# A change to a kernel

A Trainium2 kernel in raw Bass. Each change is traced through the code before it is run; then its result is given, and at the end why.

## The inputs

From the reference program:

~~~python
D_MODEL = 1024
BATCH = 1
SEQ = 1024
DEPTH = 1
N_HEADS_A = 16
N_KV_A = 2
HEAD_DIM_A = 64
GROUP_A = N_HEADS_A // N_KV_A
CMP_BLOCK = 32
CMP_STRIDE = 16
CMP_HIDDEN = 128
SEL_BLOCK = 64
SEL_TOPK = 16
WINDOW = 512
Q_BLOCK = 128
N_HEADS_R = 4
KEY_DIM_R = 128
VAL_DIM_R = 256
RET_CHUNK = 128
D_FF = ((8 * D_MODEL + 767) // 768) * 256
ROPE_THETA = 10000.0
EPS = 1e-6
NEG = -1e30
BIG = 1e9
W_Q_A = N_HEADS_A * HEAD_DIM_A
W_KV_A = 3 * 2 * N_KV_A * HEAD_DIM_A
W_G_A = 3 * N_HEADS_A
W_Q_R = N_HEADS_R * KEY_DIM_R
W_K_R = N_HEADS_R * KEY_DIM_R
W_V_R = N_HEADS_R * VAL_DIM_R
W_G_R = N_HEADS_R * VAL_DIM_R
W_MERGE = 2 * D_MODEL
IN_WIDTHS = (W_Q_A, W_KV_A, W_G_A, W_Q_R, W_K_R, W_V_R, W_G_R, W_MERGE)
IN_SPLITS = tuple(int(v) for v in np.cumsum(IN_WIDTHS)[:-1])
N_IN = sum(IN_WIDTHS)
kernel_name = "nsa_retention_gated_hybrid_block"
_drawn_inputs = setup_inputs
def setup_inputs(seed: int = 0) -> dict:
    key = jax.random.key(seed)
    ks = jax.random.split(key, 20)
    f32 = jnp.float32
    L = DEPTH
    nrm = lambda k, shape, s: jax.random.normal(k, shape, f32) * s
    gain = lambda k: 1.0 + 0.1 * jax.random.normal(k, (L, D_MODEL), f32)
    cmp_in = CMP_BLOCK * HEAD_DIM_A
    return {
        "x": jax.random.normal(ks[0], (BATCH, SEQ, D_MODEL), f32),
        "g_pre_mix": gain(ks[1]),
        "w_in": nrm(ks[2], (L, D_MODEL, N_IN), D_MODEL ** -0.5),
        "cmp_pos_k": nrm(ks[3], (L, CMP_BLOCK, HEAD_DIM_A), 0.1),
        "cmp_w1_k": nrm(ks[4], (L, cmp_in, CMP_HIDDEN), cmp_in ** -0.5),
        "cmp_w2_k": nrm(ks[5], (L, CMP_HIDDEN, HEAD_DIM_A), CMP_HIDDEN ** -0.5),
        "cmp_pos_v": nrm(ks[6], (L, CMP_BLOCK, HEAD_DIM_A), 0.1),
        "cmp_w1_v": nrm(ks[7], (L, cmp_in, CMP_HIDDEN), cmp_in ** -0.5),
        "cmp_w2_v": nrm(ks[8], (L, CMP_HIDDEN, HEAD_DIM_A), CMP_HIDDEN ** -0.5),
        "w_branch_a": nrm(ks[9], (L, N_HEADS_A * HEAD_DIM_A, D_MODEL), (N_HEADS_A * HEAD_DIM_A) ** -0.5),
        "w_branch_b": nrm(ks[10], (L, N_HEADS_R * VAL_DIM_R, D_MODEL), (N_HEADS_R * VAL_DIM_R) ** -0.5),
        "w_out": nrm(ks[11], (L, D_MODEL, D_MODEL), D_MODEL ** -0.5),
        "g_post_mix": gain(ks[12]),
        "g_pre_ffn": gain(ks[13]),
        "w_ffn_gate": nrm(ks[14], (L, D_MODEL, D_FF), D_MODEL ** -0.5),
        "w_ffn_up": nrm(ks[15], (L, D_MODEL, D_FF), D_MODEL ** -0.5),
        "w_ffn_down": nrm(ks[16], (L, D_FF, D_MODEL), D_FF ** -0.5),
        "g_post_ffn": gain(ks[17]),
    }
def setup_inputs(seed=0):
    import zlib
    import numpy as np
    out = dict(_drawn_inputs(seed))
    spreads = {}
    factors = {'cmp_pos_k': 8.0}
    for name, (base, spread) in spreads.items():
        noise = np.random.default_rng([zlib.crc32(name.encode()), seed]).standard_normal(out[name].shape)
        drawn = base * np.exp(spread * noise) if base else spread * noise
        out[name] = __import__('jax').numpy.asarray(drawn.astype(out[name].dtype))
    for name, factor in factors.items():
        out[name] = (out[name] * factor).astype(out[name].dtype)
    return out
~~~

## The kernel

This version passes the check below. Parts that the changes do not touch are left out, as marked.

~~~python
from contextlib import ExitStack
import concourse.bass as bass
from concourse import mybir
F32 = mybir.dt.float32
FR = mybir.dt.float32r
ALU = mybir.AluOpType
ACT = mybir.ActivationFunctionType
AX = mybir.AxisListType
P = 128
S = 1024
D = 1024
KC = D // P
SC = S // P
HALF = 512
DH = 64
KV = 2
NCMP = 64
RH = 4
DV = 256
FF = 2816 // P
EPS = 1e-6
ATT_SCALE = DH ** -0.5
RET_SCALE = 128 ** -0.5
PAIRS = 8
B_RET = 6
B_KV = RH * B_RET
B_Q0 = B_KV + 4
B_VG = B_Q0 + 1
B_PAIR = B_VG + 4
B_WB = B_PAIR + 3 * PAIRS
B_WA = B_WB + KC
B_WO = B_WA + KC
B_FFN = B_WO + KC
N_BLOCKS = B_FFN + 3 * FF
def groups_of(qi):
    sel = [("sel", kb, kb * P) for kb in range(qi + 1)]
    lo = max(0, qi - 4)
    win = [("win", kb, (kb - lo) * P) for kb in range(lo, qi + 1)] + [("cmp", None, 5 * P)]
    return [sel[a:a + 4] for a in range(0, len(sel), 4)] + [win[a:a + 4] for a in range(0, len(win), 4)]
def layer(nc, x_d, wst_d, norm_d, rope_a_d, rope_r_d, ret_d, mask_d, w1_d, pos_d, w2k_d, w2v_d, out_d):
    yr_d = nc.dram_tensor("y_ret_T", (KC, P, S), F32).ap()
    ya_d = nc.dram_tensor("y_att_T", (KC, P, S), F32).ap()
    ml_d = nc.dram_tensor("merge_logits_T", (2 * KC, P, S), F32).ap()
    with ExitStack() as ctx:
        def sem(name):
            return ctx.enter_context(nc.semaphore(name))
        def tile(scope, name, shape, dt=F32):
            return scope.enter_context(nc.sbuf_tensor(name, [P, *shape], dt))
        XH = tile(ctx, "act_hi", [KC, S], FR)
        XL = tile(ctx, "act_lo", [KC, S], FR)
# ... lines 51 to 60 left out
        ps = ctx.enter_context(nc.psum_tensor("ps", [P, 8, HALF], F32))
# ... lines 62 to 76 left out
        vh = tile(scr, "ret_v_hi", [SC, DV], FR)
        vl = tile(scr, "ret_v_lo", [SC, DV], FR)
        knh = tile(scr, "ret_kdec_hi", [SC, P], FR)
        knl = tile(scr, "ret_kdec_lo", [SC, P], FR)
        silu_g = tile(scr, "ret_silu_g", [2, S])
        ro = tile(scr, "ret_out", [SC, DV])
        ry = tile(scr, "ret_y_T", [2, S])
        hc = tile(scr, "ret_decays", [P + 4])
        im = tile(scr, "ret_inner", [2, P])
        imh = tile(scr, "ret_inner_hi", [2, P], FR)
        iml = tile(scr, "ret_inner_lo", [2, P], FR)
        R = tile(scr, "ret_state", [DV])
        Rh = tile(scr, "ret_state_hi", [2, DV], FR)
        Rl = tile(scr, "ret_state_lo", [2, DV], FR)
        t2 = tile(scr, "ret_cross", [2, DV])
        bst = tile(scr, "ret_bn", [SC, 6])
        mv = tile(scr, "ret_mean_var", [SC, 2])
        ve = tile(scr, "ret_var_eps", [SC])
        rsd = tile(scr, "ret_std", [SC])
        rrs = tile(scr, "ret_rstd", [SC])
        scr.close()
        sca = ExitStack()
        acos = tile(sca, "att_cos", [S])
        asin = tile(sca, "att_sin", [S])
        kk = tile(sca, "keys_hi_twice", [2, KV, S], FR)
        kl = tile(sca, "keys_lo", [2, S], FR)
        V = tile(sca, "values", [SC, 2 * KV, 2, DH], FR)
        kch = tile(sca, "cmp_keys_hi", [KV, NCMP], FR)
        kcl = tile(sca, "cmp_keys_lo", [KV, NCMP], FR)
        vc = tile(sca, "cmp_values", [KV, 2, DH], FR)
        gates = tile(sca, "gates", [SC, 48])
        qhi = tile(sca, "q_hi", [S], FR)
        qlo = tile(sca, "q_lo", [S], FR)
        maskr = tile(sca, "masks_r", [2 * P + SC * NCMP + 1], FR)
        identr = tile(sca, "ident_r", [P], FR)
        qst = [tile(sca, "q_even_pair", [2, S], FR)]
        scf = ExitStack()
        fraw = tile(scf, "kv_raw", [2, S])
        fswp = tile(scf, "kv_swapped", [S])
        POS0 = S + 16
        kcs = tile(scf, "cmp_in_k", [KV, POS0 + 32])
        vcs = tile(scf, "cmp_in_v", [KV, POS0 + 32])
        w1 = tile(scf, "cmp_w1", [2, 16, P])
        w2k = tile(scf, "cmp_w2_k_twice", [P])
        w2v = tile(scf, "cmp_w2_v", [DH])
        pos = tile(scf, "cmp_pos", [2, 16])
        hb = tile(scf, "cmp_bias", [2])
        hid = fswp[:, 0:2 * P].rearrange("p (t n) -> p t n", t=2)
        scf.close()
        raw = tile(sca, "q_raw", [S])
        swp = qlo[:].bitcast(F32)
        Ps = tile(sca, "probs_sel", [2, S])
        Pw = tile(sca, "probs_win_cmp", [2, 6 * P])
        qst.append(tile(sca, "q_odd_pair", [2, S], FR))
        PTh = tile(sca, "probs_T_hi", [3, HALF], FR)
        PTl = tile(sca, "probs_T_lo", [3, HALF], FR)
        fm = tile(sca, "merge_half", [HALF])
        yT = tile(sca, "att_y_T", [S])
        yn = tile(sca, "att_y", [2, P])
        og = tile(sca, "att_gated", [3, 2 * DH])
        mx = tile(sca, "row_max", [2, 3])
        nm = tile(sca, "neg_max", [2, 3])
        ls = tile(sca, "row_sum", [2, 3])
        lm = tile(sca, "row_sum_held", [2, 3])
        li = tile(sca, "row_sum_inv", [2, 3])
        rg = tile(sca, "row_weight", [2, 3])
        sca.close()
        scm = ExitStack()
        x2 = tile(scm, "x_mid", [SC, D])
        ring2 = tile(scm, "loaded_rows", [2, S])
        mt = tile(scm, "merge_gate", [2, S])
        scm1 = ExitStack()
        YH = tile(scm1, "mix_hi", [KC, S], FR)
        YL = tile(scm1, "mix_lo", [KC, S], FR)
        tmp = tile(scm1, "branch_gated", [S])
        scm1.close()
        xn2 = tile(scm, "x_mid_normed", [2, D])
        sg = tile(scm, "silu_gate", [S])
        ff = tile(scm, "ffn_hidden", [S])
        FH = tile(scm, "ffn_hidden_hi", [2, S], FR)
        FL = tile(scm, "ffn_hidden_lo", [2, S], FR)
        acc = tile(scm, "ffn_out", [SC, D])
        gc = tile(scm, "g_post_ffn", [D])
        scm.close()
        chunk_loaded = [sem(f"chunk_loaded{i}") for i in range(SC)]
        consts_loaded = sem("consts_loaded")
        ret_consts_loaded = sem("ret_consts_loaded")
        att_consts_loaded = sem("att_consts_loaded")
        block_loaded = [sem("block_loaded0"), sem("block_loaded1")]
        block_hi = sem("block_hi")
        block_split = sem("block_split")
        blocks_multiplied = sem("blocks_multiplied")
        zero_set = sem("zero_set")
        dve_passed = sem("dve_passed")
        block = ctx.enter_context(nc.Block())
        def matmul3(out, wh_, wl_, xh_, xl_, first, last):
            nc.tensor.matmul(out, wh_, xh_, start=first, stop=False)
            nc.tensor.matmul(out, wh_, xl_, start=False, stop=False)
            return nc.tensor.matmul(out, wl_, xh_, start=False, stop=last)
        def t_job(pe, slot, n, xh, xl, bank, k_ready=None):
            pe.wait_ge(block_split, n)
            for k in range(KC):
                if k_ready is not None:
                    pe.wait_ge(k_ready, k + 1)
                w_h, w_l = wh[:, slot, k * P:(k + 1) * P], wl[:, slot, k * P:(k + 1) * P]
                for w, x in ((w_h, xh), (w_h, xl), (w_l, xh)):
                    for half in range(2):
                        mm = nc.tensor.matmul(ps[:, bank + half, :], w, x[:, k, half * HALF:(half + 1) * HALF],
                                              start=(k == 0 and w is w_h and x is xh),
                                              stop=(k == KC - 1 and w is w_l))
            mm.then_inc(blocks_multiplied, 1)
        s1_sq, s1_ms, s1_rms, s1_rstd = sem("s1_sq"), sem("s1_ms"), sem("s1_rms"), sem("s1_rstd")
        s1_xn, s1_tr, s1_hi, s1_lo = sem("s1_xn"), sem("s1_tr"), sem("s1_hi"), sem("s1_lo")
        def turned_hi_act(act, t, hi, tr, hi_sem, bank0=0):
            s, g = divmod(t, 2)
            act.wait_ge(tr, t + 1)
            nc.scalar.activation(hi[:, 4 * g:4 * g + 4, s * P:(s + 1) * P],
                                 ps[:, bank0 + t % 4, :].rearrange("p (k n) -> p k n", k=4), ACT.Copy).then_inc(hi_sem, 1)
        def norm_lo(dve, s, hi, lo, hi_sem, lo_sem, bank0=0):
            for g in range(2):
                t = 2 * s + g
                dve.wait_ge(hi_sem, t + 1)
                at = (slice(None), slice(4 * g, 4 * g + 4), slice(s * P, (s + 1) * P))
                nc.vector.tensor_tensor(lo[at], ps[:, bank0 + t % 4, :].rearrange("p (k n) -> p k n", k=4),
                                        hi[at].bitcast(F32), ALU.subtract).then_inc(lo_sem, 1)
        def norm_T_pe(pe, rows, xn_sem, tr, lo_sem):
            for s in range(SC):
                pe.wait_ge(xn_sem, s + 1)
                for g in range(2):
                    turned_pe(pe, 2 * s + g, rows, tr, lo_sem)
        def turned_pe(pe, t, rows, tr, lo_sem, bank0=0):
            s, g = divmod(t, 2)
            if t >= 4:
                pe.wait_ge(lo_sem, t - 3)
            for k in range(4):
                mm = nc.tensor.transpose(ps[:, bank0 + t % 4, k * P:(k + 1) * P],
                                         rows[:, s % 2, (4 * g + k) * P:(4 * g + k + 1) * P], ident[:])
            mm.then_inc(tr, 1)
        def group_ms_dve(dve, g, size, sq_sem, ms_sem):
            at = slice(size * g, size * (g + 1))
            dve.wait_ge(sq_sem, size * (g + 1))
            nc.vector.tensor_scalar(ms[:, at], ss[:, at], 1.0 / D, EPS, ALU.mult, ALU.add).then_inc(ms_sem, 1)
        def group_rms_act(act, g, size, ms_sem, rms_sem):
            at = slice(size * g, size * (g + 1))
            act.wait_ge(ms_sem, g + 1)
            nc.scalar.activation(rms[:, at], ms[:, at], ACT.Sqrt).then_inc(rms_sem, 1)
        def group_rstd_dve(dve, g, size, rms_sem, rstd_sem):
            at = slice(size * g, size * (g + 1))
            dve.wait_ge(rms_sem, g + 1)
            nc.vector.reciprocal(rstd[:, at], rms[:, at]).then_inc(rstd_sem, 1)
            dve.wait_ge(rstd_sem, g + 1)
        def square_act(act, rows, s, junk, sq_sem):
            if s >= 1:
                act.wait_ge(sq_sem, s)
            nc.scalar.activation(junk, rows[:, s, :], ACT.Square, accum_out=ss[:, s:s + 1]).then_inc(sq_sem, 1)
        def s1_act(act):
            def turned(g):
                for t in range(4 * g, 4 * g + 4):
                    turned_hi_act(act, t, XH, s1_tr, s1_hi)
            for g in range(4):
                for s in (2 * g, 2 * g + 1):
                    act.wait_ge(chunk_loaded[s], 16)
                    square_act(act, xs, s, sq0[:], s1_sq)
                group_rms_act(act, g, 2, s1_ms, s1_rms)
                if g >= 1:
                    turned(g - 1)
            turned(3)
        def s1_dve(dve):
            group_ms_dve(dve, 0, 2, s1_sq, s1_ms)
            group_rstd_dve(dve, 0, 2, s1_rms, s1_rstd)
            dve.wait_ge(consts_loaded, 32)
            for s in range(SC):
                g = s // 2 + 1
                if s >= 2:
                    dve.wait_ge(s1_tr, 2 * (s - 1))
                nc.vector.scalar_tensor_tensor(out=xn[:, s % 2, :], in0=xs[:, s, :], scalar=rstd[:, s:s + 1],
                                               in1=g0[:], op0=ALU.mult, op1=ALU.mult).then_inc(s1_xn, 1)
                if s >= 2:
                    norm_lo(dve, s - 2, XH, XL, s1_hi, s1_lo)
                if g < 4 and s % 2 == 0:
                    group_ms_dve(dve, g, 2, s1_sq, s1_ms)
                if g < 4 and s % 2 == 1:
                    group_rstd_dve(dve, g, 2, s1_rms, s1_rstd)
            for s in (SC - 2, SC - 1):
                norm_lo(dve, s, XH, XL, s1_hi, s1_lo)
        def s1_pe(pe):
            pe.wait_ge(consts_loaded, 32)
            norm_T_pe(pe, xn, s1_xn, s1_tr, s1_lo)
        r_v_acc, r_v_hi, r_v_lo, r_g_half = sem("r_v_acc"), sem("r_v_hi"), sem("r_v_lo"), sem("r_gate_half")
        r_raw, r_swp, r_rope = sem("r_raw"), sem("r_swp"), sem("r_rope")
        r_rh, r_rl, r_silu = sem("r_rope_hi"), sem("r_rope_lo"), sem("r_silu")
        r_hc = sem("r_decays_loaded")
        r_kt, r_kn_hi, r_kn_lo = sem("r_kt"), sem("r_kn_hi"), sem("r_kn_lo")
        r_inner, r_u, r_o = sem("r_inner"), sem("r_u"), sem("r_o")
        r_im, r_im_hi, r_im_lo = sem("r_im"), sem("r_im_hi"), sem("r_im_lo")
        r_R, r_R_hi, r_R_lo = sem("r_R"), sem("r_R_hi"), sem("r_R_lo")
        r_t2, r_oacc = sem("r_t2"), sem("r_oacc")
        r_bn, r_mv, r_ve, r_std, r_rs = sem("r_bn"), sem("r_mv"), sem("r_ve"), sem("r_std"), sem("r_rs")
        r_xn, r_yt, r_y, r_y_stored = sem("r_xn"), sem("r_yt"), sem("r_y"), sem("r_y_stored")
        decT, dk, dq, dc = hc[:, 0:P], hc[:, P:P + 1], hc[:, P + 1:P + 2], hc[:, P + 2:P + 3]
        GATE_HEAD, GATE_STEP = 48, 6
        assert GATE_HEAD + SC * GATE_STEP == 4 * 24
        GATE_OUT = [max(0, -(-(24 * (j + 1) - GATE_HEAD) // GATE_STEP)) for j in range(4)]
        def values_pe(pe, h):
            for j in range(2):
                pe.wait_ge(block_split, h * B_RET + (j + 1))
                for k4 in range(4):
                    k = 4 * j + k4
                    for s in range(SC):
                        if k == 0 and s == 4 and not (isinstance(h, int) and h == 0):
                            pe.wait_ge(r_oacc, h * 8)
                        at = slice(s % 2 * DV, (s % 2 + 1) * DV)
                        mm = matmul3(ps[:, 4 + s // 2, at], XH[:, k, s * P:(s + 1) * P], XL[:, k, s * P:(s + 1) * P],
                                     wh[:, j, k4 * DV:(k4 + 1) * DV], wl[:, j, k4 * DV:(k4 + 1) * DV],
                                     k == 0 and s % 2 == 0, k == KC - 1 and s % 2 == 1)
                        if k == KC - 1 and s in (1, 3, 5):
                            mm.then_inc(r_v_acc, 1)
                mm.then_inc(blocks_multiplied, 1)
        def values_act(act, h):
            for b in range(4):
                if b < 3:
                    act.wait_ge(r_v_acc, h * 3 + (b + 1))
                else:
                    act.wait_ge(blocks_multiplied, h * B_RET + 2)
                nc.scalar.activation(vh[:, 2 * b:2 * b + 2, :].rearrange("p a n -> p (a n)"), ps[:, 4 + b, :],
                                     ACT.Copy).then_inc(r_v_hi, 1)
        def values_dve(dve, h):
            for b in range(4):
                dve.wait_ge(r_v_hi, h * 4 + (b + 1))
                nc.vector.tensor_tensor(vl[:, 2 * b:2 * b + 2, :].rearrange("p a n -> p (a n)"), ps[:, 4 + b, :],
                                        vh[:, 2 * b:2 * b + 2, :].rearrange("p a n -> p (a n)").bitcast(F32),
                                        ALU.subtract).then_inc(r_v_lo, 1)
        def head_pe(pe, h, last):
            for j in range(2):
                pe.wait_ge(r_v_lo, h * 4 + 2 * (j + 1))
                t_job(pe, j, h * B_RET + (3 + j), XH, XL, 4 + 2 * j)
            pe.wait_ge(r_rope, h * 6 + 3)
            pe.wait_ge(r_y, h * 4 + 4)
            for g in range(2):
                for c in range(4):
                    mm = nc.tensor.transpose(ps[:, 2 + g, c * P:(c + 1) * P],
                                             rraw[:, 1, (4 * g + c) * P:(4 * g + c + 1) * P], ident[:])
                mm.then_inc(r_kt, 1)
            def gates_to(m0, m1):
                for m in range(m0, m1):
                    j, r = divmod(m, 24)
                    (k, pas), half = divmod(r, 3), j % 2
                    if r == 0 and half == 0:
                        pe.wait_ge(block_split, h * B_RET + (5 + j // 2))
                    if r == 0 and j >= 2:
                        pe.wait_ge(r_silu, h * 4 + (j - 1))
                    w = (wl if pas == 2 else wh)[:, j // 2, k * P:(k + 1) * P]
                    x = (XL if pas == 1 else XH)[:, k, half * HALF:(half + 1) * HALF]
                    mm = nc.tensor.matmul(ps[:, half, :], w, x, start=(r == 0), stop=(r == 23))
                    if r == 23:
                        mm.then_inc(blocks_multiplied if half else r_g_half, 1)
            def inner_and_update(c):
                at = slice(c * P, (c + 1) * P)
                if c >= 2:
                    pe.wait_ge(r_im, h * 8 + (c - 1))
                matmul3(ps[:, 2 + c % 2, 0:P], rkh[:, at], rkl[:, at], rqh[:, at], rql[:, at],
                        True, True).then_inc(r_inner, 1)
                if c < SC - 1:
                    if c >= 2:
                        pe.wait_ge(r_R, h * 7 + (c - 1))
                    matmul3(ps[:, 4 + c % 2, 0:DV], knh[:, c, :], knl[:, c, :], vh[:, c, :], vl[:, c, :],
                            True, True).then_inc(r_u, 1)
            gates_to(0, GATE_HEAD)
            pe.wait_ge(r_kn_lo, h * 2 + 2)
            pe.wait_ge(r_rl, h * 2 + 2)
            inner_and_update(0)
            for c in range(SC):
                if c + 1 < SC:
                    inner_and_update(c + 1)
                gates_to(GATE_HEAD + c * GATE_STEP, GATE_HEAD + (c + 1) * GATE_STEP)
                at = slice(c * P, (c + 1) * P)
                if c >= 2:
                    pe.wait_ge(r_oacc, h * 8 + (c - 1))
                if c >= 1:
                    pe.wait_ge(r_R_lo, h * 7 + c)
                    matmul3(ps[:, 6 + c % 2, DV:2 * DV], rqh[:, at], rql[:, at], Rh[:, (c - 1) % 2, :],
                            Rl[:, (c - 1) % 2, :], True, True)
                pe.wait_ge(r_im_lo, h * 8 + (c + 1))
                matmul3(ps[:, 6 + c % 2, 0:DV], imh[:, c % 2, :], iml[:, c % 2, :], vh[:, c, :], vl[:, c, :],
                        True, True).then_inc(r_o, 1)
            pe.wait_ge(r_R, h * 7 + 7)
            if last:
                t_job(pe, 0, B_KV + 1, XH, XL, 4)
                pe.wait_ge(r_oacc, h * 8 + 8)
                t_job(pe, 1, B_KV + 2, XH, XL, 6)
            else:
                values_pe(pe, h + 1)
            pe.wait_ge(r_im, h * 8 + 8)
            pe.wait_ge(r_silu, h * 4 + 4)
            for e in range(2):
                for q in range(2):
                    pe.wait_ge(r_xn, h * 8 + 4 * (q + 1))
                    for c in range(4):
                        mm = nc.tensor.transpose(ps[:, 2 * e + q, c * P:(c + 1) * P],
                                                 ro[:, 4 * q + c, e * P:(e + 1) * P], ident[:])
                    mm.then_inc(r_yt, 1)
        def ret_pe(pe):
            pe.wait_ge(s1_lo, 2 * SC)
            values_pe(pe, 0)
            with pe.Fori(0, RH - 1) as h:
                head_pe(pe, h, False)
            head_pe(pe, RH - 1, True)
        def silu_act(act, h, j):
            if j % 2 == 0:
                act.wait_ge(r_g_half, h * 2 + (j // 2 + 1))
            else:
                act.wait_ge(blocks_multiplied, h * B_RET + (5 + j // 2))
            nc.scalar.activation(silu_g[:, j // 2, j % 2 * HALF:(j % 2 + 1) * HALF], ps[:, j % 2, :],
                                 ACT.Silu).then_inc(r_silu, 1)
        def head_act(act, h, last):
            act.dma_start(hc[:], ret_d[bass.ds(h, 1)].rearrange("a p n -> p (a n)")).then_inc(r_hc, 16)
            for j in range(2):
                act.wait_ge(blocks_multiplied, h * B_RET + (3 + j))
                nc.scalar.activation(rraw[:, 1 - j, :], ps[:, 4 + 2 * j:6 + 2 * j, :].rearrange("p a n -> p (a n)"),
                                     ACT.Copy, scale=1.0 if j == 0 else RET_SCALE).then_inc(r_raw, 1)
                act.wait_ge(r_raw, h * 2 + (j + 1))
                if j == 1:
                    act.wait_ge(r_rope, h * 6 + 3)
                for a in range(2):
                    act.dma_start(rswp[64 * a:64 * a + 64, :], rraw[64 - 64 * a:128 - 64 * a, 1 - j, :])\
                        .then_inc(r_swp, 16)
            nc.scalar.activation(rkh[:], rraw[:, 1, :], ACT.Copy).then_inc(r_rh, 1)
            act.wait_ge(r_hc, h * 16 + 16)
            for g in range(2):
                act.wait_ge(r_kt, h * 2 + (g + 1))
                nc.scalar.activation(knh[:, 4 * g:4 * g + 4, :], ps[:, 2 + g, :].rearrange("p (c n) -> p c n", c=4),
                                     ACT.Copy, scale=dk).then_inc(r_kn_hi, 1)
            act.wait_ge(r_rope, h * 6 + 6)
            nc.scalar.activation(rqh[:], rraw[:, 0, :], ACT.Copy).then_inc(r_rh, 1)
            for c in range(SC):
                act.wait_ge(r_im, h * 8 + (c + 1))
                if c >= 2:
                    act.wait_ge(r_o, h * 8 + (c - 1))
                nc.scalar.activation(imh[:, c % 2, :], im[:, c % 2, :], ACT.Copy).then_inc(r_im_hi, 1)
                if c < SC - 1:
                    act.wait_ge(r_R, h * 7 + (c + 1))
                    if c >= 2:
                        act.wait_ge(r_o, h * 8 + c)
                    nc.scalar.activation(Rh[:, c % 2, :], R[:], ACT.Copy).then_inc(r_R_hi, 1)
                for j in range(4):
                    if GATE_OUT[j] == c:
                        silu_act(act, h, j)
                if c >= 1:
                    act.wait_ge(r_o, h * 8 + (c + 1))
                    if c >= 3:
                        act.wait_ge(r_oacc, h * 8 + (c - 1))
                    nc.scalar.activation(t2[:, c % 2, :], ps[:, 6 + c % 2, DV:2 * DV], ACT.Copy, scale=dq)\
                        .then_inc(r_t2, 1)
            for j in range(4):
                if GATE_OUT[j] >= SC:
                    silu_act(act, h, j)
            act.wait_ge(r_ve, h + 1)
            nc.scalar.activation(rsd[:], ve[:], ACT.Sqrt).then_inc(r_std, 1)
            if not last:
                values_act(act, h + 1)
            act.wait_ge(r_y, h * 4 + 8)
            act.dma_start(yr_d[bass.ds(h * 2, 2)].rearrange("a p n -> p a n"), ry[:]).then_inc(r_y_stored, 16)
        def ret_act(act):
            act.wait_ge(s1_lo, 2 * SC)
            act.dma_start(rcos[:], rope_r_d[0]).then_inc(ret_consts_loaded, 16)
            act.dma_start(rsin[:], rope_r_d[1]).then_inc(ret_consts_loaded, 16)
            values_act(act, 0)
            with act.Fori(0, RH - 1) as h:
                head_act(act, h, False)
            head_act(act, RH - 1, True)
        def head_dve(dve, h, last):
            def rope(j, row):
                dve.wait_ge(r_swp, h * 64 + 32 * (j + 1))
                nc.vector.tensor_tensor(rraw[:, row, :], rraw[:, row, :], rcos[:], ALU.mult).then_inc(r_rope, 1)
                nc.vector.tensor_tensor(rswp[:], rswp[:], rsin[:], ALU.mult).then_inc(r_rope, 1)
                dve.wait_ge(r_rope, h * 6 + (3 * j + 2))
                nc.vector.tensor_tensor(rraw[:, row, :], rraw[:, row, :], rswp[:], ALU.add).then_inc(r_rope, 1)
            rope(0, 1)
            dve.wait_ge(r_rh, h * 2 + 1)
            nc.vector.tensor_tensor(rkl[:], rraw[:, 1, :], rkh[:].bitcast(F32), ALU.subtract).then_inc(r_rl, 1)
            dve.wait_ge(r_hc, h * 16 + 16)
            for g in range(2):
                dve.wait_ge(r_kn_hi, h * 2 + (g + 1))
                nc.vector.scalar_tensor_tensor(
                    out=knl[:, 4 * g:4 * g + 4, :].rearrange("p c n -> p (c n)"), in0=ps[:, 2 + g, :], scalar=dk,
                    in1=knh[:, 4 * g:4 * g + 4, :].rearrange("p c n -> p (c n)").bitcast(F32),
                    op0=ALU.mult, op1=ALU.subtract).then_inc(r_kn_lo, 1)
            rope(1, 0)
            dve.wait_ge(r_rh, h * 2 + 2)
            nc.vector.tensor_tensor(rql[:], rraw[:, 0, :], rqh[:].bitcast(F32), ALU.subtract).then_inc(r_rl, 1)
            for c in range(SC):
                dve.wait_ge(r_inner, h * 8 + (c + 1))
                nc.vector.tensor_tensor(im[:, c % 2, :], ps[:, 2 + c % 2, 0:P], decT, ALU.mult).then_inc(r_im, 1)
                if c < SC - 1:
                    dve.wait_ge(r_u, h * 7 + (c + 1))
                    if c == 0:
                        nc.vector.tensor_copy(R[:], ps[:, 4, 0:DV]).then_inc(r_R, 1)
                    else:
                        nc.vector.scalar_tensor_tensor(out=R[:], in0=R[:], scalar=dc, in1=ps[:, 4 + c % 2, 0:DV],
                                                       op0=ALU.mult, op1=ALU.add).then_inc(r_R, 1)
                dve.wait_ge(r_im_hi, h * 8 + (c + 1))
                nc.vector.tensor_tensor(iml[:, c % 2, :], im[:, c % 2, :], imh[:, c % 2, :].bitcast(F32),
# ... lines 479 to 516 left out
        def ret_dve(dve):
            nc.vector.sem_inc(r_y, 4)
            nc.vector.sem_inc(r_y_stored, 16)
            dve.wait_ge(ret_consts_loaded, 32)
            values_dve(dve, 0)
            with dve.Fori(0, RH - 1) as h:
                head_dve(dve, h, False)
            head_dve(dve, RH - 1, True)
# ... lines 525 to 533 left out
        CMPM = 2 * P
        VALID = CMPM + SC * NCMP
        def bank_of(s):
            return (s + 4) % 8
        def fixed_pe(pe):
# ... lines 539 to 543 left out
            for j in range(4):
                pe.wait_ge(block_split, B_VG + 1 + j)
                for k2 in range(2):
                    k = 2 * j + k2
                    for s in (2, 3, 4, 5, 6, 7, 0, 1):
                        if k == 0 and s in (2, 4, 6):
                            pe.wait_ge(a_raw, s // 2 + 1)
                        if k == 0 and s == 0:
                            pe.wait_ge(fill_out, 1)
                        at = slice(k2 * HALF, k2 * HALF + 304)
# ... lines 554 to 576 left out
        def swap32(act, dst, src, done):
            for a in range(4):
                b = a ^ 1
                act.dma_start(dst[32 * a:32 * a + 32], src[32 * b:32 * b + 32]).then_inc(done, 16)
        def place_cmp(act, dst, src, done):
            for v in range(KV):
                act.dma_start(dst[0:64, v, 0:S], src[64 * v:64 * v + 64, :]).then_inc(done, 16)
                act.dma_start(dst[64:128, v, 0:S - 1], src[64 * v:64 * v + 64, 1:S]).then_inc(done, 16)
        def place_keys(act, br):
            for v in range(KV):
                for a in range(2):
                    act.dma_start(kk[64 * a:64 * a + 64, br, v, :].bitcast(F32), qhi[64 * v:64 * v + 64, :].bitcast(F32)).then_inc(a_kk, 16)
        def two_banks(b):
            return ps[:, b:b + 2, :].rearrange("p a n -> p (a n)")
# ... lines 591 to 657 left out
        def rope_dve(x, y, count):
            nc.vector.tensor_tensor(x, x, acos[:], ALU.mult).then_inc(a_rope, 1)
            nc.vector.tensor_tensor(y, y, asin[:], ALU.mult).then_inc(a_rope, 1)
            nc.vector.wait_ge(a_rope, count + 2)
            nc.vector.tensor_tensor(x, x, y, ALU.add).then_inc(a_rope, 1)
# ... lines 663 to 708 left out
        UNITS = 2 * SC
        GROUPS = [groups_of(u // 2) for u in range(UNITS)]
        GOFF = [sum(len(g) for g in GROUPS[:u]) for u in range(UNITS + 1)]
        NG = GOFF[-1]
        FILL = 3 * 48
        BR = {"cmp": 0, "sel": 1, "win": 2}
        UNIT_OF = [u_ for u_ in range(UNITS) for _ in GROUPS[u_]]
        WIN0 = [len([g_ for g_ in GROUPS[u_] if g_[0][0] == "sel"]) for u_ in range(UNITS)]
        assert NG % 2 == 0
        SHARE = [9 - 1.7 * len(g_) for gs in GROUPS for g_ in gs]
        FILL_TO, FILL_AT = [], []
        for s_ in range(NG):
            last_ = FILL_TO[-1] if s_ else 0
            want_ = int((FILL - 24) * sum(SHARE[:s_ + 1]) / sum(SHARE) + 0.5)
            FILL_TO.append(min(want_, (last_ // 24 + 1) * 24))
            if FILL_TO[-1] % 24 == 0 and FILL_TO[-1] > last_:
                FILL_AT.append(s_)
        assert len(FILL_AT) == 5 and FILL_AT[-1] < NG and FILL_TO[-1] == FILL - 24
        GATED_AT = [GOFF[u_ + 1] + 1 for u_ in range(UNITS)]
        Y_AT = [GOFF[2 * q_ + 2] + 2 for q_ in range(SC)]
        TURNS = []
        for s_ in range(NG):
            TURNS += [("g", s_)] + ([("y", Y_AT.index(s_))] if s_ in Y_AT else [])
        TURNS.append(("y", SC - 1))
        assert len(TURNS) % 2 == 0
        O_BANK, F_BANK, T_BANK = 6, 7, 4
        att_s, att_mx, att_nm, att_exp = sem("att_scores"), sem("att_max"), sem("att_neg_max"), sem("att_exp")
# ... lines 736 to 752 left out
        def scores_pe(pe, n, kv0, u, part):
# ... lines 754 to 757 left out
            def block(out, k_hi, k_lo, masks):
                nc.tensor.matmul(out, q2, k_hi, start=True, stop=False)
                for col, w, m in masks:
                    nc.tensor.matmul(out[:, col:col + w], identr[:], m, start=False, stop=False)
                return nc.tensor.matmul(out, q1, k_lo, start=False, stop=True)
# ... lines 763 to 774 left out
            for g in range((nb + 3) // 4):
                a, b = (lo + 4 * g) * P, (lo + min(nb, 4 * g + 4)) * P
                masks = [(0, P, edge)] if qi >= 4 and g == 0 else []
                if g == (nb - 1) // 4:
                    masks.append(((nb - 1) % 4 * P, P, diag))
# ... lines 780 to 782 left out
        def bank_free(pe, n, turn):
            if turn >= 2:
                kind, i = TURNS[turn - 2]
                if kind == "g":
                    pe.wait_ge(att_lo, n * NG + (i + 1))
                else:
                    pe.wait_ge(att_yc, n * SC + (i + 2))
            if turn == 1:
                pe.wait_ge(att_yc, n * SC + 1)
        def turn_pe(pe, n, s):
            u = UNIT_OF[s]
            group = GROUPS[u][s - GOFF[u]]
            turn = TURNS.index(("g", s))
            pe.wait_ge(att_exp, n * 48 + (3 * u + (1 if group[0][0] == "sel" else 3)))
            bank_free(pe, n, turn)
            for j, (kind, _, col) in enumerate(group):
                probs = Ps if kind == "sel" else Pw
                mm = nc.tensor.transpose(ps[:, T_BANK + turn % 2, j * P:(j + 1) * P],
                                         probs[:, u % 2, col:col + P], ident[:])
            mm.then_inc(att_tr, 1)
        def pv_pe(pe, n, kv, s):
            u = UNIT_OF[s]
            qi, h = divmod(u, 2)
            if s == GOFF[u] and u >= 1:
                pe.wait_ge(att_og, n * UNITS + u)
            pe.wait_ge(att_lo, n * NG + (s + 1))
# ... lines 809 to 818 left out
        def y_pe(pe, n, qi):
            turn = TURNS.index(("y", qi))
            pe.wait_ge(att_y, n * UNITS + (2 * qi + 2))
            bank_free(pe, n, turn)
            nc.tensor.transpose(ps[:, T_BANK + turn % 2, 0:P], yn[:, qi % 2, :], ident[:]).then_inc(att_yt, 1)
# ... lines 824 to 836 left out
                    def fill(m0, m1):
                        fill_pe(pe, n * 3 + B_PAIR, n * 6 + 2, (B_PAIR + 3 * kv) % 2, m0, m1)
# ... lines 839 to 872 left out
        def store_gate_sp(sp, n, blk, half):
            sp.wait_ge(fill_out, n * 6 + (2 * blk + half + 3))
            sp.dma_start(ml_d[bass.ds(n + (KC if blk == 2 else 0), 1), :, half * HALF:(half + 1) * HALF]
                         .rearrange("a p n -> p (a n)"), fm[:]).then_inc(m_stored, 16)
# ... lines 877 to 880 left out
                    def load(j):
                        b = B_PAIR + 3 + 3 * kv + j
                        sp.wait_ge(block_split, i * 6 + (b - 1))
                        sp.dma_start(wraw[:, b % 2, :], wst_d[bass.ds(i * 6 + b, 1)].rearrange("a p n -> p (a n)"))\
                            .then_inc(block_loaded[b % 2], 16)
# ... lines 886 to 901 left out
            def exp(kind, out, src):
                b = BR[kind]
                nc.scalar.activation(out, src, ACT.Exp, bias=nm[:, u % 2, b:b + 1], scale=ATT_SCALE,
                                     accum_out=ls[:, u % 2, b:b + 1]).then_inc(att_exp, 1)
# ... lines 906 to 913 left out
        def hi_act(act, n, s):
            u = UNIT_OF[s]
            w = len(GROUPS[u][s - GOFF[u]]) * P
            act.wait_ge(att_tr, n * NG + (s + 1))
            if s >= 3:
                act.wait_ge(att_pv, n * NG + (s - 2))
            nc.scalar.activation(PTh[:, s % 3, 0:w], ps[:, T_BANK + TURNS.index(("g", s)) % 2, 0:w], ACT.Copy).then_inc(att_hi, 1)
        def y_act(act, n, qi):
            act.wait_ge(att_yt, n * SC + (qi + 1))
            if qi == 0:
                act.wait_ge(y_stored, n * 16 + 16)
            nc.scalar.activation(yT[:, qi * P:(qi + 1) * P], ps[:, T_BANK + TURNS.index(("y", qi)) % 2, 0:P], ACT.Copy)\
                .then_inc(att_yc, 1)
        def place_q(act, turn):
            for h in range(2):
                for a, part in ((64 * turn, qhi), (64 - 64 * turn, qlo)):
                    act.dma_start(qst[turn][a:a + 64, h, :].bitcast(F32),
                                  part[64 * h:64 * h + 64, :].bitcast(F32)).then_inc(q_asm, 16)
        def att_act(act):
# ... lines 933 to 940 left out
            with act.Fori(0, PAIRS // 2) as i:
                for kv in range(KV):
                    n = i * 2 + kv
                    for s in range(NG):
# ... lines 945 to 950 left out
                        hi_act(act, n, s)
                        if g == 0 and u >= 1 and len(GROUPS[u - 1]) - 1 == WIN0[u - 1]:
                            exp_act(act, n, u, 1)
                        if g == 1:
                            exp_act(act, n, u + 1, 0)
                        if g > WIN0[u] and g == len(GROUPS[u]) - 1:
                            exp_act(act, n, u + 1, 1)
                    if FILL_AT[-1] == NG - 1:
# ... lines 959 to 977 left out
        def lo_dve(dve, n, s):
            u = UNIT_OF[s]
            w = len(GROUPS[u][s - GOFF[u]]) * P
            dve.wait_ge(att_hi, n * NG + (s + 1))
            nc.vector.tensor_tensor(PTl[:, s % 3, 0:w], ps[:, T_BANK + TURNS.index(("g", s)) % 2, 0:w],
                                    PTh[:, s % 3, 0:w].bitcast(F32), ALU.subtract).then_inc(att_lo, 1)
        def weights_dve(dve, n, i, kv, u):
            qi, h = divmod(u, 2)
            dve.wait_ge(att_exp, n * 48 + (3 * u + 3))
            nc.vector.tensor_scalar(lm[:, u % 2, :], ls[:, u % 2, :], 1e-30, None, ALU.max).then_inc(att_c, 1)
            dve.wait_ge(att_c, n * 48 + (3 * u + 1))
            nc.vector.reciprocal(li[:, u % 2, :], lm[:, u % 2, :]).then_inc(att_c, 1)
            dve.wait_ge(att_c, n * 48 + (3 * u + 2))
            nc.vector.tensor_tensor(rg[:, u % 2, :], li[:, u % 2, :],
                                    gates[:, qi, bass.ds(i * 12 + (6 * kv + 3 * h), 3)], ALU.mult).then_inc(att_c, 1)
        def gated_dve(dve, n, u):
            qi, h = divmod(u, 2)
            dve.wait_ge(att_pv, n * NG + GOFF[u + 1])
            dve.wait_ge(att_c, n * 48 + (3 * u + 3))
            nc.vector.tensor_tensor(og[:], ps[:, O_BANK, 0:3 * P].rearrange("p (c d) -> p c d", c=3),
                                    rg[:, u % 2, :].unsqueeze(2).to_broadcast([P, 3, P]), ALU.mult).then_inc(att_og, 1)
            dve.wait_ge(att_og, n * UNITS + (u + 1))
            nc.vector.tensor_reduce(yn[:, qi % 2, h * DH:(h + 1) * DH], og[:].rearrange("p b (t d) -> p d (b t)", t=2), AX.X, ALU.add)\
                .then_inc(att_y, 1)
# ... lines 1002 to 1021 left out
        def rope_pool(pool, r):
            tt = nc.gpsimd.tensor_tensor
            pool.wait_ge(q_swp, r * 64 + 64)
            tt(raw[:], raw[:], acos[:], ALU.mult).then_inc(q_steps, 1)
            tt(swp, swp, asin[:], ALU.mult).then_inc(q_steps, 1)
            pool.wait_ge(q_steps, r * 4 + 2)
            tt(raw[:], raw[:], swp, ALU.add).then_inc(q_steps, 1)
            pool.wait_ge(q_steps, r * 4 + 3)
        def rope_pool_split(pool, r):
            tt = nc.gpsimd.tensor_tensor
            tt(qhi[:], raw[:], zero[:].to_broadcast([P, S]), ALU.add).then_inc(q_steps, 1)
            pool.wait_ge(q_steps, r * 4 + 4)
            tt(qlo[:], raw[:], qhi[:].bitcast(F32), ALU.subtract).then_inc(q_roped, 1)
# ... lines 1035 to 1052 left out
        def merge_pe(pe):
            for xh, xl, b0, ready in ((YH, YL, B_WB, 0), (XH, XL, B_WA, KC)):
                pe.wait_ge(m_lo, ready + 1)
                with pe.Fori(0, 2) as i:
                    for j in range(4):
                        pe.wait_ge(m_out, i * 4 + (ready + j + 1))
                        if j == 0:
                            pe.wait_ge(block_split, i * 4 + (b0 + 1))
                        merge_job(pe, (b0 + j) % 2, i * 4 + (b0 + j + 1), xh, xl, 2 * j, ready)
        def merge_job(pe, slot, n, xh, xl, bank, ready):
            pe.wait_ge(block_split, n)
            for k in range(KC):
                pe.wait_ge(m_lo, ready + k + 1)
                w_h, w_l = wh[:, slot, k * P:(k + 1) * P], wl[:, slot, k * P:(k + 1) * P]
                for w, x in ((w_h, xh), (w_h, xl), (w_l, xh)):
                    for half in range(2):
                        mm = nc.tensor.matmul(ps[:, bank + half, :], w, x[:, k, half * HALF:(half + 1) * HALF],
                                              start=(k == 0 and w is w_h and x is xh),
                                              stop=(k == KC - 1 and w is w_l))
            mm.then_inc(blocks_multiplied, 1)
        def load_ret_sp(sp):
            sp.wait_ge(att_s, PAIRS * 32 + 2)
            sp.wait_ge(q_roped, PAIRS + 1)
            sp.wait_ge(r_y_stored, 16 * (RH + 1))
            for k in range(KC):
                sp.dma_start(x2[:, k, :], yr_d[k]).then_inc(chunk_loaded[k], 16)
        def merge_act(act):
            act.wait_ge(q_asm, (PAIRS + 1) * 64)
            def load_y(k):
                if k >= 2:
                    act.wait_ge(m_lo, KC + k - 1)
                act.dma_start(ring2[:, k % 2, :], ya_d[k]).then_inc(m_ld[k % 2], 16)
            def split_y(k):
                if k < KC:
                    act.wait_ge(chunk_loaded[k], 32)
                    nc.scalar.activation(YH[:, k, :], x2[:, k, :], ACT.Copy).then_inc(m_hi, 1)
                    return
                k -= KC
                act.wait_ge(m_ld[k % 2], 16 * (k // 2 + 1))
                nc.scalar.activation(XH[:, k, :], ring2[:, k % 2, :], ACT.Copy).then_inc(m_hi, 1)
                if k + 2 < KC:
                    load_y(k + 2)
            def load_gate(n):
                if n >= 2:
                    act.wait_ge(m_out, 4 + n - 1)
                act.dma_start(mt[:, n % 2, :], ml_d[n]).then_inc(mt_ld[n % 2], 16)
# ... lines 1099 to 1121 left out
            def split_y(k):
                dve.wait_ge(m_hi, k + 1)
                hi, lo, src = (YH, YL, x2[:, k, :]) if k < KC else (XH, XL, ring2[:, k % 2, :])
                nc.vector.tensor_tensor(lo[:, k % KC, :], src, hi[:, k % KC, :].bitcast(F32),
                                        ALU.subtract).then_inc(m_lo, 1)
# ... lines 1127 to 1152 left out
        FREE_T = 4
        def x_rows(s):
            return ring2[:, s, :] if s < 2 else acc[:, s, :]
        def out_pe(pe):
            for nh in range(2):
                for j in range(4):
                    b = B_WO + 4 * nh + j
                    pe.wait_ge(block_split, b + 1)
                    for k2 in range(2):
# ... lines 1162 to 1164 left out
                        for s in range(SC):
                            if nh == 0 and k == 0 and s % 2 == 0:
                                pe.wait_ge(m_out, 4 + 2 * KC - 3 + s // 2)
                            if nh == 1 and k == 0:
                                pe.wait_ge(o_out, s + 1)
                            at = slice(k2 * HALF, (k2 + 1) * HALF)
                            mm = matmul3(ps[:, s, :], YH[:, k, s * P:(s + 1) * P], YL[:, k, s * P:(s + 1) * P],
                                         wh[:, b % 2, at], wl[:, b % 2, at], k == 0, k == KC - 1)
                            if nh == 1 and k == KC - 1 and s < SC - 1:
                                mm.then_inc(o_done, 1)
                    mm.then_inc(blocks_multiplied, 1)
        def out_act(act):
# ... lines 1177 to 1205 left out
            for g in range(2):
                for s in range(4 * g, 4 * g + 4):
# ... lines 1208 to 1210 left out
                    nc.scalar.activation(sg[:], x2[:, s, :], ACT.Square, accum_out=ss[:, s:s + 1]).then_inc(p_sq, 1)
                    if g == 1 and s < 6:
                        for t in range(4 * (s - 4), 4 * (s - 3)):
                            turned_hi_act(act, t, XH, p_tr, p_hi, FREE_T)
# ... lines 1215 to 1236 left out
            def residual(s):
                dve.wait_ge(chunk_loaded[s], 48)
                nc.vector.scalar_tensor_tensor(out=x2[:, s, :], in0=x2[:, s, :], scalar=rstd[:, s:s + 1],
                                               in1=x_rows(s), op0=ALU.mult, op1=ALU.add).then_inc(o_x2, 1)
            def rows_rstd(g):
                at = slice(4 * g, 4 * g + 4)
                dve.wait_ge(p_sq, 4 * g + 4)
                nc.vector.tensor_scalar(ms[:, at], ss[:, at], 1.0 / D, EPS, ALU.mult, ALU.add).then_inc(p_ms, 1)
                dve.wait_ge(p_rms, g + 1)
                nc.vector.reciprocal(rstd[:, at], rms[:, at]).then_inc(p_rstd, 1)
                dve.wait_ge(p_rstd, g + 1)
            def normed(s):
                if s >= 2:
                    dve.wait_ge(p_tr, 2 * (s - 1))
                nc.vector.scalar_tensor_tensor(out=xn2[:, s % 2, :], in0=x2[:, s, :], scalar=rstd[:, s:s + 1],
                                               in1=mt[:, 1, :], op0=ALU.mult, op1=ALU.mult).then_inc(p_xn, 1)
# ... lines 1253 to 1268 left out
        def turn_normed_pe(pe, s):
            pe.wait_ge(p_xn, s + 1)
            for g in range(2):
                turned_pe(pe, 2 * s + g, xn2, p_tr, p_lo, FREE_T)
        def ffn_start_pe(pe):
            def first_blocks(half, m0, m1):
                for m in range(m0, m1):
                    blk, (k, pas) = m // 24, divmod(m % 24, 3)
                    slot = (B_FFN + blk) % 2
                    w = (wl if pas == 2 else wh)[:, slot, k * P:(k + 1) * P]
                    x = (XL if pas == 1 else XH)[:, k, half * HALF:(half + 1) * HALF]
                    mm = nc.tensor.matmul(ps[:, 2 * blk + half, :], w, x, start=(m % 24 == 0), stop=(m % 24 == 23))
                    if half == 1 and m % 24 == 23:
                        mm.then_inc(blocks_multiplied, 1)
            pe.wait_ge(o_scaled, 2 * SC)
# ... lines 1284 to 1297 left out
        DOWN = 2 * SC
        def ffn_gate_up_pe(pe, c, b, slot):
            pe.wait_ge(f_silu, c)
            t_job(pe, slot, b + 1, XH, XL, 0)
            pe.wait_ge(f_mul, c)
            t_job(pe, 1 - slot, b + 2, XH, XL, 2)
        def ffn_down_pe(pe, c, odd, b, slot, first=False):
            pe.wait_ge(block_split, b + 1)
            pe.wait_ge(f_lo, c + 1)
            for t in range(DOWN):
                s, nh = divmod(t, 2)
                if not (first and t < 4):
                    pe.wait_ge(f_add, c * DOWN + (t - 3))
                at = slice(nh * HALF, (nh + 1) * HALF)
                mm = matmul3(ps[:, 4 + t % 4, :], FH[:, odd, s * P:(s + 1) * P], FL[:, odd, s * P:(s + 1) * P],
                             wh[:, slot, at], wl[:, slot, at], True, True)
                mm.then_inc(f_down if t < DOWN - 1 else blocks_multiplied, 1)
# ... lines 1315 to 1328 left out
        def ffn_chunk_act(act, c, odd, gate_block):
            act.wait_ge(blocks_multiplied, gate_block + 1)
            nc.scalar.activation(sg[:], two_banks(0), ACT.Silu).then_inc(f_silu, 1)
            act.wait_ge(f_mul, c + 1)
            nc.scalar.activation(FH[:, odd, :], ff[:], ACT.Copy).then_inc(f_hi, 1)
# ... lines 1334 to 1349 left out
        def ffn_mul_dve(dve, c, gate_block, later=True):
            dve.wait_ge(f_silu, c + 1)
            dve.wait_ge(blocks_multiplied, gate_block + 2)
            if later:
                dve.wait_ge(f_lo, c)
            nc.vector.tensor_tensor(ff[:], two_banks(2), sg[:], ALU.mult).then_inc(f_mul, 1)
        def ffn_lo_dve(dve, c, odd):
            dve.wait_ge(f_hi, c + 1)
            nc.vector.tensor_tensor(FL[:, odd, :], ff[:], FH[:, odd, :].bitcast(F32), ALU.subtract).then_inc(f_lo, 1)
        def ffn_add_dve(dve, c, down_block, t, first=False):
            s, nh = divmod(t, 2)
            if t < DOWN - 1:
                dve.wait_ge(f_down, c * (DOWN - 1) + (t + 1))
            else:
                dve.wait_ge(blocks_multiplied, down_block + 1)
            tile_ = acc[:, s, nh * HALF:(nh + 1) * HALF]
            if first:
                nc.vector.tensor_copy(tile_, ps[:, 4 + t % 4, :]).then_inc(f_add, 1)
            else:
                dve.wait_ge(f_add, c * DOWN + (t + 1 - DOWN))
                nc.vector.tensor_tensor(tile_, tile_, ps[:, 4 + t % 4, :], ALU.add).then_inc(f_add, 1)
# ... lines 1371 to 1385 left out
            def last_normed(s):
                nc.vector.scalar_tensor_tensor(out=acc[:, s, :], in0=acc[:, s, :], scalar=rstd[:, s:s + 1],
                                               in1=gc[:], op0=ALU.mult, op1=ALU.mult).then_inc(e_nrm, 1)
# ... lines 1389 to 1406 left out
        def ffn_pool(pool):
            for s in range(4):
                pool.wait_ge(e_nrm, s + 1)
                nc.gpsimd.tensor_tensor(acc[:, s, :], acc[:, s, :], x2[:, s, :], ALU.add).then_inc(e_y[0], 1)
# ... lines 1411 to 1416 left out
            def load_blocks(first, last):
                with sp.Fori(0, (last - first) // 2) as i:
                    for j in range(2):
                        sp.wait_ge(block_split, i * 2 + (first - 1 + j))
                        sp.dma_start(wraw[:, j, :], wst_d[bass.ds(i * 2 + (first + j), 1)].rearrange("a p n -> p (a n)"))\
                            .then_inc(block_loaded[j], 16)
# ... lines 1423 to 1432 left out
            def split(slot, b, loads, reused=True):
                pool.wait_ge(block_loaded[slot], loads * 16)
                if reused:
                    pool.wait_ge(blocks_multiplied, b - 1)
                nc.gpsimd.tensor_tensor(wh[:, slot, :], wraw[:, slot, :], zero[:].to_broadcast([P, 1024]),
                                        ALU.add).then_inc(block_hi, 1)
                pool.wait_ge(block_hi, b + 1)
                nc.gpsimd.tensor_tensor(wl[:, slot, :], wraw[:, slot, :], wh[:, slot, :].bitcast(F32),
                                        ALU.subtract).then_inc(block_split, 1)
# ... lines 1442 to 1454 left out
        def _(pe):
            s1_pe(pe)
            ret_pe(pe)
            att_pe(pe)
            merge_pe(pe)
            ffn_pe(pe)
        @block.scalar
        def _(act):
            act.dma_start(ident[:], norm_d[4, :, 0:P]).then_inc(consts_loaded, 16)
            act.dma_start(g0[:], norm_d[0]).then_inc(consts_loaded, 16)
            s1_act(act)
            ret_act(act)
            att_act(act)
            merge_act(act)
            ffn_act(act)
        @block.vector
        def _(dve):
            s1_dve(dve)
            ret_dve(dve)
            att_dve(dve)
            merge_dve(dve)
            ffn_dve(dve)
def kernel(**inputs):
# ... lines 1478 to 1485 left out
    def t_blocks(w):
        return list(w.reshape(KC, P, -1, P).transpose(2, 1, 0, 3).reshape(-1, P, 1024))
    def row_blocks(w, n):
        per = 1024 // n
        return list(w.reshape(KC // per, per, P, n).transpose(0, 2, 1, 3).reshape(-1, P, 1024))
# ... lines 1491 to 1509 left out
    blocks.append(down[FF - 1])
    assert len(blocks) == N_BLOCKS
    norm = np.zeros((5, P, D), np.float32)
    for i, name in enumerate(("g_pre_mix", "g_post_mix", "g_pre_ffn", "g_post_ffn")):
        norm[i] = np.broadcast_to(a[name][0], (P, D))
    norm[4, :, :P] = np.eye(P)
    def rope(d):
        half = d // 2
        inv = np.float32(10000.0) ** (-np.arange(half, dtype=np.float32) * np.float32(2.0) / np.float32(d))
        ang = (inv[:, None] * np.arange(S, dtype=np.float32)[None, :]).astype(np.float32).astype(np.float64)
        cos, sin = np.cos(ang), np.sin(ang)
        t = np.stack([np.concatenate([cos, cos]), np.concatenate([-sin, sin])])
        return np.ascontiguousarray(np.tile(t, (1, P // d, 1)).astype(np.float32))
# ... lines 1523 to 1555 left out
    for name in arrays:
        arrays[name] = np.ascontiguousarray(arrays[name])
        args.append(nc.dram_tensor(name, arrays[name].shape, F32, kind="ExternalInput").ap())
    args.append(nc.dram_tensor("out", (S, D), F32, kind="ExternalOutput").ap())
# ... lines 1560 to 1563 left out
~~~

## The check

Each version is built for the chip and then run in the instruction-level simulator with its race detector on. The run must end, and the outputs must be finite and agree with the reference within bounds. A version can fail by a data race, a semaphore race, a deadlock, NaN or inf, wrong values, a read of memory that it has not written, or a refusal by the build. The simulator fills memory that was never written with NaN and refuses most reads of bytes that still belong to an earlier tile.

## Change 1, to the kernel above

~~~diff
--- before.py
+++ after.py
@@ -274,7 +274,7 @@
         r_bn, r_mv, r_ve, r_std, r_rs = sem("r_bn"), sem("r_mv"), sem("r_ve"), sem("r_std"), sem("r_rs")
         r_xn, r_yt, r_y, r_y_stored = sem("r_xn"), sem("r_yt"), sem("r_y"), sem("r_y_stored")
         decT, dk, dq, dc = hc[:, 0:P], hc[:, P:P + 1], hc[:, P + 1:P + 2], hc[:, P + 2:P + 3]
-        GATE_HEAD, GATE_STEP = 48, 6
+        GATE_HEAD, GATE_STEP = 56, 5
         assert GATE_HEAD + SC * GATE_STEP == 4 * 24
         GATE_OUT = [max(0, -(-(24 * (j + 1) - GATE_HEAD) // GATE_STEP)) for j in range(4)]
         def values_pe(pe, h):
~~~

### Trace

1. The diff has one hunk. It changes `GATE_HEAD, GATE_STEP` from 48, 6 to 56, 5. These constants feed the assert, `GATE_OUT`, `gates_to(0, GATE_HEAD)` and the eight per-chunk calls in `head_pe`. Touched are PSUM banks 0 and 1 (gate logits), `r_g_half`, `blocks_multiplied`, and the waits on `block_split` and `r_silu`. No buffer or shape changes.

2. Does the assert hold? 56 + 8*5 = 96 = 4*24, so it holds. The chunk ranges are 56..61, 61..66, 66..71, 71..76, 76..81, 81..86, 86..91 and 91..96. Every m from 0 to 95 is issued once, in order, so the accumulation groups r = 0..23 stay whole.

3. `GATE_OUT` by hand. j=0: 24-56 = -32, and -(32//5) = -6, clipped to 0. j=1: 48-56 = -8, giving -1, clipped to 0. j=2: 16 over 5 rounds up to 4. j=3: 40 over 5 gives 8. The old constants gave 0, 0, 4, 8 as well, so ACT calls `silu_act` at the same places: j=0 and j=1 inside the loop at c=0, j=2 at c=4, j=3 after the loop.

4. Does the later part of the gate stream match ACT's places? j=2 ends at m=71, the first matmul of the chunk at c=3 (71..76), and ACT takes it at c=4. j=3 starts at m=72, also in c=3, and waits for `r_silu` at h*4+2, which is j=1's activation from c=0. ACT reaches that from `r_im` and `r_R` of chunk 0. The wait for j=3 is therefore harmless once chunk 0 has been issued.

5. What does the longer head contain? The old head was m = 0..47, that is j=0 and j=1 only, and neither meets `if r == 0 and j >= 2`. The new head runs to m=55. At m=48, `divmod(48, 24)` gives j=2, r=0, half=0. Two waits come up: `pe.wait_ge(block_split, h * B_RET + (5 + j // 2))`, which is 6 at h=0, and `pe.wait_ge(r_silu, h * 4 + (j - 1))`, which is 1 at h=0.

6. Can the `block_split` wait be met? Block index 5 uses slot 1, and `split` asks `blocks_multiplied` for b-1 = 4. The two value blocks and the first two `t_job` calls give 4 before the head starts. That wait can be met; the lines of the Pool driver are left out, but its printed `split` shows no obstacle.

7. Can `r_silu` reach 1? Its printed increment is in `silu_act`. For j=0 that first needs `r_g_half` at 1, given at m=23. ACT must also reach the call, which stands in `for c in range(SC)` at c=0, behind `act.wait_ge(r_im, h * 8 + (c + 1))` and `act.wait_ge(r_R, h * 7 + (c + 1))`. At h=0 both want 1.

8. Who raises `r_im` to 1? In `head_dve`, `dve.wait_ge(r_inner, h * 8 + (c + 1))` precedes the multiply that carries `.then_inc(r_im, 1)`. `r_inner` at 1 comes from the first `matmul3` of `inner_and_update(0)`. `r_R` likewise needs `r_u` at 1, from the same call.

9. Where does PE issue `inner_and_update(0)`? After `gates_to(0, GATE_HEAD)`, then after the waits on `r_kn_lo` and `r_rl`. PE is one instruction stream. The skill's architecture page says that each engine has its own program counter and that engines synchronize only through semaphores. The reorder window named on the TensorE page pulls only LDWEIGHTS ahead, never a MATMUL, so the inner matmul cannot pass the blocked one.

10. The ring at h=0: PE stands at m=48 waiting for `r_silu` at 1; ACT stands at c=0 waiting for `r_im` at 1; DVE stands at c=0 waiting for `r_inner` at 1; `r_inner` is issued only after PE's m=48. With the old head, PE issued inner products 0 and 1 before m=48, so the ring was open.

11. Could another increment break it? `ret_dve` primes only `r_y` and `r_y_stored` in the printed code. Part of `head_dve` is left out, but it lies after the blocked `r_inner` wait at c=0, so nothing there can run first. The stop does not depend on timing.

12. Are there races before that point? Banks 0 and 1 are written for j=0 and j=1 in the same order as before, and the j=2 write to bank 0 is held by the very wait that never ends. Nothing new executes ahead of the stop.

13. Forecast: the first head's retention stage hangs on every schedule, with PE, ACT and DVE waiting in a circle. No other fault comes earlier.

Verdict before the run: it deadlocks (chance of passing: 2 in 100).

### Result

The version deadlocked.

~~~text
DeadlockException: Deadlock detected!
simulate(): machine quiescent with 24 timeline(s) still parked — deadlock:
  core 0 I-11137: parked on SemWait { wait: SyncWait { sync_type: semaphore, id: 114, ant_name: Some("block_split"), wait_mode: sem_ge_reg, wait_value: None, wait_reg: Some("SP_tmp_72") }, receive_overhead_ns: 0 }
  core 0 I-350: parked on SemWait { wait: SyncWait { sync_type: semaphore, id: 115, ant_name: Some("blocks_multiplied"), wait_mode: sem_ge_reg, wait_value: None, wait_reg: Some("Pool_tmp_347") }, receive_overhead_ns: 35 }
  core 0 I-6702: parked on SemWait { wait: SyncWait { sync_type: semaphore, id: 143, ant_name: Some("r_im"), wait_mode: sem_ge_reg, wait_value: None, wait_reg: Some("Activation_tmp_6699") }, receive_overhead_ns: 8 }
  core 0 I-8464: parked on SemWait { wait: SyncWait { sync_type: semaphore, id: 140, ant_name: Some("r_inner"), wait_mode: sem_ge_reg, wait_value: None, wait_reg: Some("DVE_tmp_8461") }, receive_overhead_ns: 7 }
  core 0 I-992: parked on SemWait { wait: SyncWait { sync_type: semaphore, id: 135, ant_name: Some("r_silu"), wait_mode: sem_ge_reg, wait_value: None, wait_reg: Some("PE_tmp_989") }, receive_overhead_ns: 29 }
[cut]
~~~

## Trying a fix

Steps 7 to 10 found the fault. Activation's parked `r_im`, DVE's `r_inner` and PE's `r_silu` are that ring. Its missing link is `inner_and_update(0)`, so the repair issues that call between m=47 and m=48 and keeps 56 and 5.

~~~diff
--- before.py
+++ after.py
@@ -342,8 +342,9 @@
                     matmul3(ps[:, 4 + c % 2, 0:DV], knh[:, c, :], knl[:, c, :], vh[:, c, :], vl[:, c, :],
                             True, True).then_inc(r_u, 1)
-            gates_to(0, GATE_HEAD)
+            gates_to(0, 2 * 24)
             pe.wait_ge(r_kn_lo, h * 2 + 2)
             pe.wait_ge(r_rl, h * 2 + 2)
             inner_and_update(0)
+            gates_to(2 * 24, GATE_HEAD)
             for c in range(SC):
                 if c + 1 < SC:
~~~

Inner product 0 and update 0 now precede m=48, so DVE raises `r_im` and `r_R`, and ACT reaches `silu_act` for j=0. All 96 gate matmuls stay in order, and the bank 0 rewrite still waits for `r_silu`. The new risk is that inner product 1 now follows m=48 to 55. ACT needs nothing from it before j=0, and the left-out DVE lines at c=0 likely follow both increments that ACT needs. Chance of passing: 94 in 100.

The patched version passed the check.

The run confirms that issuing `inner_and_update(0)` between m=47 and m=48 cures the deadlock and that the rest passes the check; the patched version was not run on a chip. It keeps 56 and 5, but m=48 to 55 now stand behind the `r_kn_lo` and `r_rl` waits, so their overlap with those waits is given up. In the printed part of `head_dve`, both increments that ACT needs at c=0 stand before the left-out lines.

## Why change 1 failed

The rule that decides the case is that a wait in an in-order queue cannot depend on work which that queue issues later. It comes from the code's waits and program order, with the Trainium skill's TensorE page stating that MATMULs are not reordered. Before the change the head ended at m=47, ahead of any j>=2 wait. A chip would hang as well, since its engines meet only through the same semaphores.

The trace in hindsight. The forecast was right. Steps 5 and 7 to 10 decided it, and they hold. The failing run bears out step 11: no hidden increment opened the ring. Step 6 leaned on omitted Pool driver lines; the report puts PE on `r_silu`, not on `block_split`, so that wait was passed. Step 12's freedom from earlier races fits a run that ended in the deadlock. The patched version passed with the constants of the change, so the fault was the place of the m=48 wait before chunk 0's products and not the numbers 56 and 5 themselves.

To carry over. When work on an in-order queue is moved ahead of other work, list the waits inside the moved part, and follow each to its increment to see whether that chain needs something the same queue issues later.
